# A change to a kernel

A Trainium2 kernel in raw Bass. Each change is traced through the code before it is run; then its result is given, and at the end why.

## The inputs

From the reference program:

~~~python
D_MODEL = 1024
BATCH = 1
SEQ = 1024
DEPTH = 2
DEC_BATCH = 1
DEC_SEQ = 32
PAST_LEN = 512
CHUNK = 64
N_EVEN = (DEPTH + 1) // 2
N_ODD = DEPTH // 2
SSM_WIDTH = D_MODEL // 2
SSM_GROUP = 16
SSM_GROUPS = SSM_WIDTH // SSM_GROUP
SSM_STATE = 64
DT_MIN = 1e-3
DT_MAX = 1e-1
HEAD_DIM = 64
N_HEADS = (D_MODEL // 2) // HEAD_DIM
N_KV_HEADS = 2
GQ = N_HEADS // N_KV_HEADS
WINDOW = 128
WINDOW_CHUNKS = WINDOW // CHUNK
ROPE_THETA = 10000.0
EVEN_IN = SSM_WIDTH + (N_HEADS + 2 * N_KV_HEADS) * HEAD_DIM
CONV_WIDTH = 3
N_MEM = 256
X_HEADS = 4
X_HEAD_DIM = D_MODEL // X_HEADS
D_FF = 2816
EPS = 1e-6
NEG = -1e30
kernel_name = 'hybrid_s5_swa_shortconv_stream_step'
F32 = jnp.float32
~~~

The reference program's inputs, by name, type and shape:

~~~text
x_prompt: float32 [1, 1024, 1024]
x_sample: float32 [1, 32, 1024]
mem_prompt: float32 [1, 256, 1024]
cache_win_k: float32 [1, 1, 128, 2, 64]
cache_win_v: float32 [1, 1, 128, 2, 64]
state_ssm_re: float32 [1, 1, 32, 64]
state_ssm_im: float32 [1, 1, 32, 64]
state_conv_mix: float32 [1, 1, 2, 1024]
state_conv_ffn: float32 [2, 1, 2, 2816]
cache_mem_k: float32 [2, 1, 256, 4, 256]
cache_mem_v: float32 [2, 1, 256, 4, 256]
norm_mix: float32 [2, 1024]
norm_xattn: float32 [2, 1024]
norm_ffn: float32 [2, 1024]
norm_final: float32 [1024]
w_in_even: float32 [1, 1024, 1280]
w_out_even: float32 [1, 1024, 1024]
ssm_a_re: float32 [1, 32, 64]
ssm_a_im: float32 [1, 32, 64]
ssm_log_dt: float32 [1, 32, 64]
ssm_b_re: float32 [1, 32, 64, 16]
ssm_b_im: float32 [1, 32, 64, 16]
ssm_c_re: float32 [1, 32, 16, 64]
ssm_c_im: float32 [1, 32, 16, 64]
ssm_d: float32 [1, 32, 16]
w_glu: float32 [1, 512, 512]
attn_sinks: float32 [1, 8]
w_in_odd: float32 [1, 1024, 3072]
conv_mix_w: float32 [1, 3, 1024]
w_out_odd: float32 [1, 1024, 1024]
xattn_wq: float32 [2, 1024, 1024]
xattn_wkv: float32 [2, 1024, 2048]
xattn_wo: float32 [2, 1024, 1024]
ffn_w_up: float32 [2, 1024, 5632]
ffn_conv_w: float32 [2, 3, 2816]
ffn_w_down: float32 [2, 2816, 1024]
~~~

## The kernel

This version passes the check below. Parts that the changes do not touch are left out, as marked.

~~~python
from contextlib import ExitStack
import numpy as np
import concourse.bass as bass
from concourse import mybir
F32, F32R, I32 = mybir.dt.float32, mybir.dt.float32r, mybir.dt.int32
ALU = mybir.AluOpType
ACT = mybir.ActivationFunctionType
AX = mybir.AxisListType
P = 128
D, KT = 1024, 8
SEQ, DEC = 1024, 32
NCH, CW = 3, 352
# ... lines 13 to 17 left out
CK, NCK = 8, SEQ // 8
# ... lines 19 to 45 left out
A_OPS = ("A11", "S1", "S2", "A12", "S3", "A21", "A22", "S4")
SLOTS = {"g": dict(A11=0, S1=1, S2=2, A12=3, S3=1, A21=2, A22=0, S4=1),
         "v": dict(A11=3, S1=2, S2=1, A12=0, S3=2, A21=1, A22=3, S4=2)}
D_SLOTS = {"g": (3, 2, 1, 0), "v": (0, 1, 2, 3)}
# ... lines 50 to 56 stand in the diff
        self.sem, self.n = sem, len(names)
        self.k = {x: start + before * len(names) + i + 1 for i, x in enumerate(names)}
    def at(self, name, i=0):
        return self.sem, i * self.n + self.k[name]
GAIN = {"inp": "g_mix0", "x0": "g_x0", "f0": "g_f0", "c1": "g_mix1", "x1": "g_x1", "f1": "g_f1", "fin": "g_fin"}
QSLOT = {"k": 0, "q0": 1, "q1": 0, "q2": 1, "q3": 0}
ADDS = {"out": 32, "x0": 32, "f0": 88, "c1": 32, "x1": 32, "f1": 88}
# ... lines 64 to 69 left out
def build(nc, a):
    with ExitStack() as ctx:
# ... lines 72 to 148 left out
        VB = put("VB", [P, 11, P])
# ... lines 150 to 166 left out
        HR, HI = put("HR", [P, 16, CC + 1]), put("HI", [P, 16, CC + 1])
# ... lines 168 to 171 left out
        S1, S2 = put("S1", [P, 16, NCK + DEC // CK]), put("S2", [P, 16, NCK + DEC // CK])
# ... lines 173 to 197 left out
        def slot_hi(x):
            return WH[:, x // 2, (x % 2) * 512:(x % 2) * 512 + 512]
        def slot_lo(x):
            return WL[:, x // 2, (x % 2) * 512:(x % 2) * 512 + 512]
# ... lines 202 to 205 left out
        def down_raw(h, x="v"):
            return ((WR[:, 0, :], WR[:, 1, :]) if x == "g" else (LNV[:, 0:BLK], RA[:]))[h // 2].rearrange("p (k c) -> p k c", k=2)[:, :, (h % 2) * 256:(h % 2) * 256 + 256]
        def as_down(x):
            return x.rearrange("p (k c) -> p k c", k=2)
        def early_t4(k):
            return LNV[:, k * CW:(k + 1) * CW] if k < 3 else RA[:, 0:CW]
        def gcol(e, c):
            return GF[:, e, 2 + c * CW:2 + (c + 1) * CW]
        def tapc(e, c):
            return TAPF[:, e, c * CW:(c + 1) * CW]
# ... lines 216 to 252 left out
        for q in NORMS:
            n_act[q] = Steps(sem(f"norm_{q}_act"), [s + str(m) for m in range(KT) for s in ({"inp": ["sq", "hi"], "fin": ["sq"]}.get(q, ["sq", "hi"]))])
            if q == "fin":
                n_act[q] = Steps(n_act[q].sem, [f"sq{j}" for j in range(NCH * KT)])
# ... lines 257 to 260 left out
        add = {q: sem(f"add_{q}") for q in ADDS}
# ... lines 262 to 271 left out
        ivec = Steps(sem("inp_vec"), names)
        iact = Steps(sem("inp_act"), [x + s for x in INP for s in {"u": "PS", "V": "ab"}.get(x[0], "")])
        zeroed, tm_made = sem("mixer_zeroed"), sem("tm_made")
        mix_ld, uj_out, ug_in = sem("mix_loads"), sem("u_to_dram"), sem("u_by_group")
        aa_act = Steps(sem("scores_act"), [f"exp{h}" for h in range(8)] + ["esink"])
        aa_vec = Steps(sem("scores_vec"), ["s0", "s1", "s2", "s3", "max", "maxs", "neg", "ds"])
        aa_pe = Steps(sem("scores_pe"), ["S0", "S1", "S2", "S3"])
        ab_act = Steps(sem("values_act"), [f"sc{h}" for h in range(8)] + ["PTa", "PTb", "YB"])
        ab_vec = Steps(sem("values_vec"), ["sum", "rec", "PTc", "PTd"])
        ab_pe = Steps(sem("values_pe"), ["PTa", "PTb", "PTc", "PTd", "PV"])
# ... lines 282 to 288 left out
        glu_act = Steps(sem("glu_act"), [f"bh{j}" for j in four] + [s + str(j) for j in four for s in ("gp", "gs", "gh")]
                        + [s + str(j) for j in four for s in ("sig", "hi")])
        glu_vec = Steps(sem("glu_vec"), [f"bl{j}" for j in four] + [f"gl{j}" for j in four]
# ... lines 292 to 295 left out
        for l in (0, 1):
# ... lines 297 to 301 left out
            xv[l] = Steps(sem(f"x{l}_vec"), ["ql0", "ql1s", "ql1a", "ql1b"] + skew([("nm", 0), ("rc", 1), ("pn", 1), ("pl", 3)], 12,
                                                                 {6: "ols", 10: "ola"}, "olb") + ["olc"])
            xa[l] = Steps(sem(f"x{l}_act"), ["kh", "vh", "qh0", "qh1s", "qh1a", "qh1b"]
                          + skew([("ex", 0), ("ph", 2)], 11, {5: "ohs", 9: "oha"}, "ohb") + ["ohc"])
            last = ["pl8", "ola", "olb", "olc"]
            xvl[l] = Steps(xv[l].sem, [x for x in xv[l].k if x not in last] + last)
            last = ["ph8", "oha", "ohb", "ohc"]
            xal[l] = Steps(xa[l].sem, [x for x in xa[l].k if x not in last] + last)
            xp[l] = Steps(sem(f"x{l}_pe"), skew([("S", 0), ("T", 2)], 11, {4: "Vs", 8: "Va"}, "Vb") + ["Vc"])
            xk[l] = Steps(sem(f"x{l}_pool"), ["kl", "vl"])
            xc[l] = sem(f"x{l}_query_chunks")
            xq[l] = sem(f"x{l}_first_chunks")
            xe[l] = Steps(sem(f"x{l}_queries"), [f"e{j}" for j in range(2 * NCH)])
# ... lines 315 to 317 left out
        fv, fa, fp, fhi, flo, fraw, ft_raw, ft_hi, ft_lo = {}, {}, {}, {}, {}, {}, {}, {}, {}
        halves = ["D0", "D1", "D2", "D3"]
        f_sems = {x: sem("ffn_" + x) for x in ("first_vec", "first_act", "products", "vec", "act", "half_hi", "half_lo")}
        f_raw = [sem(f"ffn_raw_{x}") for x in ("gate0", "gate1", "first", "second")]
        f_sums, f_sums_hi, f_sums_lo = sem("ffn_sums"), sem("ffn_sums_hi"), sem("ffn_sums_lo")
        made = ("sumS1", "A11", "S1", "sumS2", "S2", "A12", "sumS3", "S3", "A21", "A22", "sumS4", "S4")
        for l in (0, 1):
            fv0[l] = Steps(f_sems["first_vec"], ["prompt0", "gate0", "w0", "st0", "a0", "b0", "c0", "sp0", "sm0", "hid0", "prompt1", "gate1", "lo0",
                                                 "w1", "st1", "a1", "b1", "c1", "sp1", "sm1", "hid1", "lo1"], l)
            fa0[l] = Steps(f_sems["first_act"], [s + str(e) for e in (0, 1) for s in ("silu", "smp", "na", "nb", "hi")], l)
            fz[l] = sem(f"f{l}_zeroed")
            fp[l] = Steps(f_sems["products"], ["g" + x for x in PRODUCTS] + [f"d{o}" for o in range(KT)] + ["v" + x for x in PRODUCTS], 10 * l, 114 * l)
            vec = (["gU2", "gx0p", "gx0", "gU3", "gC22", "gr22", "gC11", "gx1p", "gx1", "gC12", "gr12", "gC21", "gr21"]
                   + [s + str(e) for e in (0, 1) for s in ("w", "st", "a", "b", "c")] + ["sp0", "sm0", "sp1", "sm1", "vU2", "vx0", "vU3", "vC22"])
            vec_end = ["vm22", "vC11", "vx1", "vC12", "hid0", "vC21", "hid1", "lo0", "lo1"]
            vec_tail = ["vm22", "vC11", "lo02", "vx1", "lo11", "lo00", "vC12", "hid0", "lo12", "vC21", "hid1", "lo01", "lo10"]
            fv[l] = Steps(f_sems["vec"], vec + vec_end, 10 * l, 4 * l)
            fvt[l] = Steps(f_sems["vec"], vec + vec_tail, 0, fv[l].at("gU2", 9)[1] - 1)
            scal = ["gs1"] + [s + str(e) for e in (0, 1) for s in ("silu", "smp", "na", "nb")] + ["vs1"]
            fa[l] = Steps(f_sems["act"], scal + ["hi0", "hi1"], 10 * l, 4 * l)
# ... lines 338 to 360 stand in the diff
            j = {"g": 0, "v": 2}[x]
            return past(fraw["c"][j + second], 16 * craw[x].k[tag])
        steps = []
        taps = [[f"{x}{e}" for x in ("w", "st", "a", "b", "c")] for e in (0, 1)]
        for g in range(4):
            if g == 0:
                early = [x + "0" for x in ("ccp", "ccs", "cqp", "cqs", "zzp", "zzq", "zzs")] + taps[0] + ["sp0", "sm0"]
                early += [x + "1" for x in ("ccp", "ccs", "cqp", "cqs", "zzp", "zzq", "zzs")] + ["w1", "st1", "a1"]
            else:
                early = ["C" + x for x in ("U2", "x0p", "x0", "U3", "C22", "r22", "C11", "x1p", "x1", "C12", "r12", "C21", "r21")]
# ... lines 371 to 377 stand in the diff
                early += ["Bm22", "BC11", "lo02", "Bx1", "lo11", "lo00", "BC12", "hid0", "lo12", "BC21", "hid1", "lo01", "lo10"]
            steps += [f"{g}{x}" for x in early]
        cv = Steps(sem("c1_vec"), steps)
        steps = []
# ... lines 382 to 388 stand in the diff
        st_out = {q: sem(f"{q}_state_out") for q in ("f0", "c1", "f1")}
        outs = sem("outputs")
        fin, last_tile = sem("fin_y"), sem("last_tiles")
# ... lines 392 to 394 left out
        def _(dv):
# ... lines 396 to 476 left out
            def norm_lo(q, m):
                dv.wait_ge(*n_act[q].at(f"hi{m}"))
# ... lines 479 to 552 left out
                mark["C"] = do(dv.tensor_scalar(T2[:], T2[:], -1.0, None, ALU.mult))
# ... lines 554 to 719 left out
            for j in range(4):
# ... lines 721 to 723 left out
                dv.wait_ge(*glu_act.at(f"hi{j}"))
# ... lines 725 to 814 left out
            def conv_taps(s, e, wname, width, sname, i, filled, between=None, tiles=(GF, TAPF, FWF), f=None, tag=""):
# ... lines 816 to 822 left out
                dv.wait_ge(*s.at(filled, i))
# ... lines 824 to 836 left out
            def ffn(l, nxt):
# ... lines 838 to 842 left out
                def scale(s, e, i, made):
                    dv.wait_ge(*made)
                    dv.tensor_tensor(TAPF[:, e, 0:SEQ], TAPF[:, e, 0:SEQ], RSTD[:, 0:SEQ], ALU.mult).then_inc(s.sem, 1)
                    dv.tensor_tensor(TAPF[:, e, S0:TW], SMP[:, e, :], RSTD[:, S0:TW], ALU.mult).then_inc(s.sem, 1)
# ... lines 847 to 879 left out
                def low_piece(e, c, made):
                    dv.wait_ge(*made)
                    dv.tensor_tensor(chunk(HL[:, e, :], c), tapc(e, c), chunk(HH[:, e, :], c).bitcast(F32), ALU.subtract).then_inc(v.sem, 1)
                def group(g, last=False):
                    i = g - 1
                    def op(name, out, in0, in1, how, *needs):
                        for n in needs:
                            dv.wait_ge(*n)
                        dv.tensor_tensor(out, in0, in1, how).then_inc(v.sem, 1)
# ... lines 889 to 906 left out
                    def down_add(m):
                        dv.wait_ge(*te.at(f"d{m}", i))
                        if not first:
                            dv.wait_ge(add[q], g * 8 + (m - 15))
                        dv.tensor_tensor(tiled(X[:, m, :]), tiled(X[:, m, :]), pset(m % 2), ALU.add).then_inc(add[q], 1)
# ... lines 912 to 954 left out
            def final():
                def scale(c, o):
                    if o == 0:
                        dv.wait_ge(n_rs["fin"], 2 * c + 2)
                    x = token_chunk(X[:, o, :], c)
                    dv.scalar_tensor_tensor(out=x, in0=x, scalar=col("g_fin", o), in1=chunk(RSTD, c), op0=ALU.mult, op1=ALU.mult).then_inc(fin, 1)
# ... lines 961 to 973 left out
            def conv(nxt):
# ... lines 975 to 979 left out
                def op(out, in0, in1, how, *needs):
                    for n in needs:
                        dv.wait_ge(*n)
                    dv.tensor_tensor(out, in0, in1, how).then_inc(v.sem, 1)
# ... lines 984 to 988 left out
                def scale(g, e):
                    op(TAPF[:, e, 0:SEQ], TAPF[:, e, 0:SEQ], RSTD[:, 0:SEQ], ALU.mult, ac.at(f"{g}smp{e}"), v.at(f"{g}c{e}"))
                    op(TAPF[:, e, S0:TW], SMP[:, e, :], RSTD[:, S0:TW], ALU.mult)
                def taps(g, e, filled, between=None):
                    conv_taps(v, e, "cm_w", KT, "cm_s", 0, filled, between, tiles=tiles, f=g * 2 + e, tag=str(g))
# ... lines 994 to 1029 left out
                def down_add(g, m):
                    dv.wait_ge(*te.at(f"{g}d{m}"))
                    if g > 1:
                        dv.wait_ge(add[q], g * 8 + (m - 15))
                    dv.tensor_tensor(tiled(X[:, m, :]), tiled(X[:, m, :]), pset(m % 2), ALU.add).then_inc(add[q], 1)
                def second_pair(g):
# ... lines 1036 to 1038 left out
                    op(GF[:, 0, 2 + 2 * CW:2 + SEQ], b["x0"][:, 0:SEQ - 2 * CW], GF[:, 0, 2 + 2 * CW:2 + SEQ], ALU.mult, te.at(x + "X0"), v.at(f"{g}cqs1"))
                    op(samples(0), b["x0"][:, CW - DEC:CW], samples(0), ALU.mult)
                    op(tapc(1, 0), tapc(0, 0), b["b2"], ALU.add, te.at(x + "P7"))
                    op(tapc(1, 1), tapc(1, 0), b["b3"], ALU.subtract, v.at(x + "U3"))
                    op(gcol(1, 1), tapc(1, 1), gcol(1, 1), ALU.mult, v.at(x + "C22"))
                    op(gcol(0, 0), b["b1"], gcol(0, 0), ALU.mult, te.at(x + "P2"))
                    op(GF[:, 1, 2 + 2 * CW:2 + SEQ], b["x1"][:, 0:SEQ - 2 * CW], GF[:, 1, 2 + 2 * CW:2 + SEQ], ALU.mult, te.at(x + "X1"))
                    op(samples(1), b["x1"][:, CW - DEC:CW], samples(1), ALU.mult)
                    op(tapc(0, 1), tapc(0, 1), b["b3"], ALU.subtract, te.at(x + "P3"))
                    op(gcol(0, 1), tapc(0, 1), gcol(0, 1), ALU.mult, v.at(x + "C12"))
                    def last_piece(k):
# ... lines 1050 to 1055 stand in the diff
                    dv.tensor_tensor(HL[:, e, :], TAPF[:, e, 0:TW], HH[:, e, :].bitcast(F32), ALU.subtract).then_inc(v.sem, 1)
                def low_piece(e, c, made):
                    dv.wait_ge(*made)
                    dv.tensor_tensor(chunk(HL[:, e, :], c), tapc(e, c), chunk(HH[:, e, :], c).bitcast(F32), ALU.subtract).then_inc(v.sem, 1)
# ... lines 1060 to 1075 stand in the diff
                        low_piece(0, 2, ac.at("3hi02"))
                    op(tapc(1, 2), b["x1"], tapc(1, 2), ALU.mult, te.at(x + "X1"))
                    if g == 3:
                        low_piece(1, 1, ac.at("3hi11"))
                        low_piece(0, 0, ac.at("3hi00"))
                    op(gcol(0, 1), gcol(0, 1), b["b3"], ALU.subtract, te.at(x + "P3"))
                    op(tapc(0, 1), gcol(0, 1), tapc(0, 1), ALU.mult, v.at(x + "C12"))
                    if g == 3:
                        low_piece(1, 2, ac.at("3hi12"))
                    op(gcol(1, 0), gcol(1, 0), b["b4"], ALU.add, te.at(x + "P4"))
                    op(tapc(1, 0), gcol(1, 0), tapc(1, 0), ALU.mult, v.at(x + "C21"))
# ... lines 1087 to 1094 left out
                taps(0, 0, "0zzs0")
                scale(0, 0)
                plain(1)
# ... lines 1098 to 1110 stand in the diff
            cross(0, "out", "f0")
            ffn(0, "c1")
            conv("x1")
            cross(1, "c1", "f1")
# ... lines 1115 to 1117 left out
        def _(pe):
# ... lines 1119 to 1372 left out
            def cross(l):
# ... lines 1374 to 1456 left out
                def queries(nb):
                    for s in (0, 1):
                        pe.wait_ge(w_lo, nb + (s + 1))
                        pe.wait_ge(add["out" if l == 0 else "c1"], 31 + s)
# ... lines 1461 to 1493 left out
            def a_tile(n, s, ps, free, wait_x=None, rest=None):
                pe.wait_ge(w_lo, n + 1)
                pe.wait_ge(*free)
# ... lines 1497 to 1507 left out
            def ffn(l):
# ... lines 1509 to 1515 left out
                def product(x, name, op, bank, start, stop):
                    out, slot = PS[:, bank, 0:CW], SLOTS[x][op]
# ... lines 1518 to 1524 left out
                def third_chunk(x, ops, bank, i):
                    out = PS[:, bank, 0:CW]
                    for h, op in enumerate(ops):
                        pe.wait_ge(*lo.at(x + op, i))
                        slot = SLOTS[x][op]
# ... lines 1530 to 1534 left out
                def group(g):
                    i = g - 1
                    first = isinstance(g, int) and g == 1
                    def pair(x, banks):
                        for name, op, bank, start, stop in (("P1", "A11", "b1", True, True), ("P5", "S1", "b3", True, True), ("P6", "S2", "b2", True, True),
# ... lines 1540 to 1542 left out
                            if x == "g":
                                if first:
# ... lines 1545 to 1548 left out
                                    if name in ("P5", "P6", "P7", "P4"):
                                        pe.wait_ge(*past(ft_lo[l], {"P5": 4, "P6": 5, "P7": 6, "P4": 8}[name]))
                                elif name in ("P1", "P6", "X0", "X1"):
                                    pe.wait_ge(*v.at({"P1": "vU3", "P6": "vx0", "X0": "vx1", "X1": "vC21"}[name], i - 1))
# ... lines 1553 to 1559 left out
                            if name == "P2":
                                pe.wait_ge(*ac.at(x + "s1", i))
                            if name == "P3":
                                pe.wait_ge(*v.at(x + "C22", i))
# ... lines 1564 to 1569 left out
                    pe.wait_ge(*(v0.at("lo1") if first else v.at("lo1", i - 1)))
                    for o in range(KT):
                        if o % 2 == 0:
                            pe.wait_ge(*lo.at(f"D{o // 2}", i))
# ... lines 1574 to 1577 left out
                        slot = D_SLOTS["g"][o // 2]
# ... lines 1579 to 1654 left out
            def conv():
# ... lines 1656 to 1660 left out
                def product(x, name, op, bank, start, stop):
                    slot = SLOTS[MIXER_SLOTS[x]][op]
# ... lines 1663 to 1671 left out
                def third_chunk(x, ops, bank):
                    out = PS[:, BANKS[MIXER_BANKS[x]][bank], 0:CW]
                    for h, op in enumerate(ops):
                        pe.wait_ge(*lo.at(x + op))
                        slot = SLOTS[MIXER_SLOTS[x]][op]
# ... lines 1677 to 1681 left out
                def pair(x, free):
                    def at(name):
                        if name in free:
                            pe.wait_ge(*free[name])
                        if x == "0B" and name in ("P5", "P6", "P7", "P4"):
                            pe.wait_ge(*past(ft_lo["c"], {"P5": 4, "P6": 5, "P7": 6, "P4": 8}[name]))
                    at("P1")
                    product(x, "P1", "A11", "b1", True, True)
                    at("P5")
                    product(x, "P5", "S1", "b3", True, True)
                    at("P6")
                    product(x, "P6", "S2", "b2", True, True)
                    at("X0")
                    third_chunk(x, ("A11", "A12"), "x0")
                    at("P7")
                    pe.wait_ge(*v.at(x + "U2"))
                    product(x, "P7", "S3", "b2", False, True)
                    pe.wait_ge(*ac.at(x + "s1"))
                    product(x, "P2", "A12", "b1", False, True)
                    at("X1")
                    third_chunk(x, ("A21", "A22"), "x1")
                    pe.wait_ge(*v.at(x + "C22"))
                    product(x, "P3", "S4", "b3", False, True)
                    at("P4")
                    product(x, "P4", "A22", "b4", True, True)
                def down(g):
                    for o in range(KT):
# ... lines 1709 to 1718 stand in the diff
                                mm = mms(PS[:, 3 * (o % 2) + c, 0:CW], slot_hi(slot)[:, w], slot_lo(slot)[:, w], chunk(HH[:, k, :], c), chunk(HL[:, k, :], c),
                                         k == 0, k == 1)
                        mm.then_inc(te.sem, 1)
                pair("0B", {"P6": v.at("0ccs1"), "P4": v.at("0zzs1")})
# ... lines 1723 to 1732 stand in the diff
            conv()
            cross(1)
            ffn(1)
        @block.sync
        def _(sp):
# ... lines 1738 to 1767 left out
            def ffn_stream(l, skipped):
# ... lines 1769 to 1775 left out
                def group(g, more):
# ... lines 1777 to 1787 left out
                    sp.wait_ge(*lo.at("D1", i))
                    sp.dma_start(LNV[:, 0:BLK], block(g, 3)).then_inc(raw[2][0], 16)
                    sp.wait_ge(*lo.at("D3", i))
# ... lines 1791 to 1798 left out
            def mixer_stream():
# ... lines 1800 to 1803 left out
                def load(x, half, block):
                    buf = (WR[:, half, :] if x == "g" else LNV[:, 0:BLK] if half == 0 else RA[:])
                    sp.dma_start(buf, a["w"][r + block]).then_inc(fraw["c"][2 * (x == "v") + half][0], 16)
# ... lines 1807 to 1809 left out
                load("g", 0, 2)
                sp.wait_ge(w_lo, n + 4)
                load("g", 1, 5)
                for g in (1, 2, 3):
                    b = 8 * g - 2
                    x, y = MIXER_SLOTS[f"{g}C"], MIXER_SLOTS[f"{g}V"]
                    if g == 1:
                        sp.wait_ge(*past(ft_lo["c"], 8))
                    else:
                        sp.wait_ge(*lo.at(f"{g - 1}VS4"))
# ... lines 1820 to 1834 stand in the diff
            stream(N0["inp"] + 2, N0["outb"] + 2)
            sp.wait_ge(tile_done, T0["outb"])
            sp.wait_ge(rot_out, 32)
            for t, nm in ((TMR, "tm"), (ER, "er"), (EI, "ei")):
                if nm == "tm":
                    sp.wait_ge(*ivec.at("rot_q3"))
                    sp.wait_ge(par_vec, mark["C"])
# ... lines 1842 to 1879 left out
        def _(pool):
# ... lines 1881 to 1892 left out
            def blocks(upto):
                lo, hi = done[0] // 2, upto // 2
# ... lines 1895 to 1910 left out
            for t, lo, w, so in parts:
                hr, hi = HR[:, t, lo:lo + w], HI[:, t, lo:lo + w]
                er, ei = ER[:, t, 1:w + 1], EI[:, t, 1:w + 1]
                s1, s2 = S1[:, t, so:so + w], S2[:, t, so:so + w]
# ... lines 1915 to 1920 left out
            for x, (t, lo, w, so) in enumerate(parts[1:] + parts[:1]):
                pool.wait_ge(ssm_scan, 2 + 16 * min(x + 1, 4))
                hr, hi = HR[:, t, lo:lo + w], HI[:, t, lo:lo + w]
                er, ei = ER[:, t, 1:w + 1], EI[:, t, 1:w + 1]
                s1, s2 = S1[:, t, so:so + w], S2[:, t, so:so + w]
# ... lines 1926 to 1951 left out
            def ffn_blocks(l):
                n, hi, lo, raw, te = N0[f"f{l}"], fhi[l], flo[l], fraw[l], fp[l]
                def half_low(x, op, i):
                    pool.wait_ge(*hi.at(x + op, i))
                    slot = SLOTS[x][op]
                    pool.tensor_tensor(slot_lo(slot), raw_of(x, op), slot_hi(slot).bitcast(F32), ALU.subtract).then_inc(lo.sem, 1)
                def down_low(h, i):
                    pool.wait_ge(*hi.at(f"D{h}", i))
                    pool.tensor_tensor(as_down(slot_lo(D_SLOTS["g"][h])), down_raw(h), as_down(slot_hi(D_SLOTS["g"][h])).bitcast(F32), ALU.subtract).then_inc(lo.sem, 1)
                def weight_sum(x, op, u, w, how, i):
                    pool.tensor_tensor(raw_of(x, op), raw_of(x, u), raw_of(x, w), how).then_inc(lo.sem, 1)
                def early_operands(x, i, count, between=None):
                    pool.wait_ge(*past(raw[1 if x == "g" else 3], count))
                    weight_sum(x, "S1", "A21", "A22", ALU.add, i)
                    half_low(x, "A11", i)
                    half_low(x, "S1", i)
                    pool.wait_ge(*lo.at(x + "S1", i))
                    weight_sum(x, "S2", "S1", "A11", ALU.subtract, i)
                    if between:
                        between()
                    half_low(x, "S2", i)
                    half_low(x, "A12", i)
                def late_operands(x, i, third=True):
                    if third:
                        pool.wait_ge(*lo.at(x + "A12", i))
                        weight_sum(x, "S3", "A11", "A21", ALU.subtract, i)
                        half_low(x, "S3", i)
                    half_low(x, "A21", i)
                    half_low(x, "A22", i)
                    weight_sum(x, "S4", "S2", "A12", ALU.subtract, i)
                    half_low(x, "S4", i)
# ... lines 1983 to 2022 left out
            def mixer_blocks():
                n, hi, lo = N0["c1"], fhi["c"], flo["c"]
                def half_low(x, op):
                    pool.wait_ge(*hi.at(x + op))
                    m = MIXER_SLOTS[x]
                    slot = SLOTS[m][op]
                    pool.tensor_tensor(slot_lo(slot), raw_of(m, op), slot_hi(slot).bitcast(F32), ALU.subtract).then_inc(lo.sem, 1)
# ... lines 2030 to 2032 left out
                def early_operands(x):
                    pool.wait_ge(*mixer_raw(MIXER_SLOTS[x], x, 1))
                    weight_sum(x, "S1", "A21", "A22", ALU.add)
                    half_low(x, "A11")
                    half_low(x, "S1")
                    pool.wait_ge(*lo.at(x + "S1"))
                    weight_sum(x, "S2", "S1", "A11", ALU.subtract)
                    half_low(x, "S2")
                    half_low(x, "A12")
                def third_operand(x):
                    pool.wait_ge(*lo.at(x + "A12"))
                    weight_sum(x, "S3", "A11", "A21", ALU.subtract)
                    half_low(x, "S3")
                def late_operands(x):
                    half_low(x, "A21")
                    half_low(x, "A22")
                    weight_sum(x, "S4", "S2", "A12", ALU.subtract)
# ... lines 2050 to 2057 stand in the diff
                pool.wait_ge(*past(ft_hi["c"], 8))
                pool.tensor_tensor(TR[:, 0], TR[:, 0], TR[:, 2], ALU.subtract).then_inc(ft_lo["c"][0], 1)
                pool.wait_ge(*past(ft_hi["c"], 12))
                pool.wait_ge(*past(ft_lo["c"], 1))
# ... lines 2062 to 2071 left out
                early_operands("0B")
                third_operand("0B")
                pool.wait_ge(*past(ft_hi["c"], 17))
                for k0, k1 in ((0, 3), (3, 4)):
                    src = LNV[:].rearrange("p (k c) -> p k c", k=3) if k0 == 0 else RA[:, 0:CW].unsqueeze(1)
# ... lines 2077 to 2088 stand in the diff
                lo_block(n + 4, 0)
                lo_block(n + 5, 1)
            def last_sums():
                for c in range(NCH):
# ... lines 2093 to 2097 left out
            for ph, nxt in (("out", "x0"), ("x0", "f0"), ("f0", "c1"), ("c1", "x1"), ("x1", "f1"), ("f1", "fin")):
# ... lines 2099 to 2118 left out
        def _(act):
# ... lines 2120 to 2125 left out
            def norm_tile(q, m, x_final):
                act.wait_ge(*x_final)
                if q == "inp":
                    act.activation(SQN[:, m, :], XR[:, m, :], ACT.Square).then_inc(n_act[q].sem, 1)
                    act.activation(XH[:, m, :], XR[:, m, :], ACT.Copy, scale=col(GAIN[q], m)).then_inc(n_act[q].sem, 1)
# ... lines 2131 to 2135 left out
                if q != "fin":
                    act.activation(XH[:, m, :], X[:, m, :], ACT.Copy, scale=col(GAIN[q], m)).then_inc(n_act[q].sem, 1)
            def rstd(q):
                for c in range(NCH):
                    act.wait_ge(n_tot[q], c + 1)
                    act.activation(chunk(LNV[:], c), PS[:, 6 + c % 2, 0:CW], ACT.Ln, bias=EPSC[:], scale=1.0 / D).then_inc(n_rs[q], 1)
                act.wait_ge(n_rs[q], 3)
                for c in range(NCH):
                    act.activation(chunk(RSTD[:], c), chunk(LNV[:], c), ACT.Exp, scale=-0.5).then_inc(n_rs[q], 1)
# ... lines 2145 to 2199 left out
            act.dma_start(VB[:, 9, :], a["past_v"]).then_inc(mix_ld, 16)
            n = N0["inp"]
            for j, x in enumerate(INP):
# ... lines 2203 to 2208 left out
                if x == "VT":
# ... lines 2210 to 2212 left out
                    act.activation(VB[:, 1:9, :].rearrange("p (b s) c -> p b (s c)", b=2), PS[:, 3 * s:3 * s + 2, :], ACT.Copy).then_inc(iact.sem, 1)
                    act.activation(VB[0:DEC, 10, :], PS[0:DEC, 3 * s + 2, 0:P], ACT.Copy).then_inc(iact.sem, 1)
# ... lines 2215 to 2222 left out
                if x == "Rq0":
                    act.wait_ge(par_vec, mark["C"])
# ... lines 2225 to 2260 left out
            def att(k, s, nq=P, values=True, scores=True):
# ... lines 2262 to 2278 left out
                if scores:
# ... lines 2280 to 2282 left out
                    for h in range(8):
                        act.activation(SB[0:nq, s, h, :], SB[0:nq, s, h, :], ACT.Copy, scale=SMX[0:nq, s, 48 + h:49 + h]).then_inc(ab_act.sem, 1)
# ... lines 2285 to 2416 left out
            def ffn(l, nxt):
                q, v, ac, te, lo, hi, raw = f"f{l}", fv[l], fa[l], fp[l], flo[l], fhi[l], fraw[l]
                v0, ac0 = fv0[l], fa0[l]
                n, t0 = N0[q], T0[q]
                def gated(s, g, e, made):
                    act.wait_ge(*made)
                    act.activation(TAPF[:, e, 0:SEQ], TAPF[:, e, 0:SEQ], ACT.Silu).then_inc(s.sem, 1)
                    act.activation(SMP[:, e, :], TAPF[:, e, S0 + 2:TW + 2], ACT.Silu).then_inc(s.sem, 1)
                    new_states(s, g, e, GF, STG)
# ... lines 2426 to 2428 left out
                def high_piece(e, c, made):
                    act.wait_ge(*made)
                    act.activation(chunk(HH[:, e, :], c), tapc(e, c), ACT.Copy).then_inc(ac.sem, 1)
                def half_high(x, op, i, *needs):
                    for need in needs:
                        act.wait_ge(*need)
                    act.activation(slot_hi(SLOTS[x][op]), raw_of(x, op), ACT.Copy).then_inc(hi.sem, 1)
                def down_high(h, i, *needs):
                    for need in needs:
                        act.wait_ge(*need)
                    act.activation(as_down(slot_hi(D_SLOTS["g"][h])), down_raw(h), ACT.Copy).then_inc(hi.sem, 1)
# ... lines 2440 to 2442 left out
                for j, h, c in ((2, 0, 1), (0, 0, 0), (1, 4, 1)):
                    for k in range(4):
                        act.activation(TR[:, j, k, :], chunk(X[:, h + k, :], c), ACT.Copy, scale=col(GAIN[q], h + k)).then_inc(ft_hi[l][0], 1)
# ... lines 2446 to 2462 left out
                def group(g, more):
                    i = g - 1
                    def first_product(x, bank, needs):
                        act.wait_ge(*te.at(x + "P1", i))
                        for need in needs:
                            act.wait_ge(*need)
                        act.activation(gcol(0, 0), PS[:, bank, 0:CW], ACT.Copy).then_inc(ac.sem, 1)
                    def late_operands(x):
                        half_high(x, "S3", i, te.at(x + "P5", i), lo.at(x + "sumS3", i))
                        half_high(x, "A21", i, te.at(x + "P6", i))
                        half_high(x, "A22", i, te.at(x + "X0", i))
                        half_high(x, "S4", i, te.at(x + "P7", i), lo.at(x + "sumS4", i))
# ... lines 2475 to 2512 left out
                act.wait_ge(*ac.at("nb1", 9))
# ... lines 2514 to 2519 left out
            def final():
                def root(c):
                    act.wait_ge(n_tot["fin"], c + 1)
                    act.activation(chunk(LNV[:], c), PS[:, 6 + c % 2, 0:CW], ACT.Ln, bias=EPSC[:], scale=1.0 / D).then_inc(n_rs["fin"], 1)
                    act.wait_ge(n_rs["fin"], 2 * c + 1)
                    act.activation(chunk(RSTD[:], c), chunk(LNV[:], c), ACT.Exp, scale=-0.5).then_inc(n_rs["fin"], 1)
# ... lines 2526 to 2536 left out
            def conv(nxt):
                q, v, ac, te, lo, hi = "c1", cv, ca, fp["c"], flo["c"], fhi["c"]
                n, t0 = N0[q], T0[q]
                def gated(g, e):
                    act.wait_ge(*v.at(f"{g}c{e}"))
                    act.activation(SMP[:, e, :], TAPF[:, e, S0 + 2:TW + 2], ACT.Copy).then_inc(ac.sem, 1)
                    new_states(ac, g, e)
# ... lines 2544 to 2546 left out
                def high_piece(e, c, made):
                    act.wait_ge(*made)
                    act.activation(chunk(HH[:, e, :], c), tapc(e, c), ACT.Copy).then_inc(ac.sem, 1)
                def half_high(x, op, *needs):
                    for need in needs:
                        act.wait_ge(*need)
                    m = MIXER_SLOTS[x]
                    act.activation(slot_hi(SLOTS[m][op]), raw_of(m, op), ACT.Copy).then_inc(hi.sem, 1)
# ... lines 2555 to 2562 stand in the diff
                        act.wait_ge(*need)
                    act.activation(out, PS[:, BANKS[MIXER_BANKS[x]]["b1"], 0:CW], ACT.Copy).then_inc(ac.sem, 1)
                def early_operands(x, free):
                    half_high(x, "A11", mixer_raw(MIXER_SLOTS[x], x, 0), free[0])
                    half_high(x, "S1", lo.at(x + "sumS1"), free[1])
                    half_high(x, "S2", lo.at(x + "sumS2"), free[2])
                    half_high(x, "A12", free[3])
                def behind(x):
                    return [te.at(x + y) for y in ("P2", "X1", "P3", "P4")]
                def late_operands(x):
                    half_high(x, "S3", te.at(x + "P5"), lo.at(x + "sumS3"))
                    half_high(x, "A21", te.at(x + "P6"))
                    half_high(x, "A22", te.at(x + "X0"))
                    half_high(x, "S4", te.at(x + "P7"), lo.at(x + "sumS4"))
# ... lines 2577 to 2579 left out
                for j, h, c in ((2, 0, 1), (0, 0, 0), (1, 4, 1)):
                    for k in range(4):
                        act.activation(TR[:, j, k, :], chunk(X[:, h + k, :], c), ACT.Copy, scale=col(GAIN[q], h + k)).then_inc(ft_hi["c"][0], 1)
# ... lines 2583 to 2588 left out
                gated(0, 0)
                half_high("0B", "A11", mixer_raw("g", "0B", 0), (tile_done, t0 + 3))
                half_high("0B", "S1", lo.at("0BsumS1"))
                half_high("0B", "S2", lo.at("0BsumS2"), (tile_done, t0 + 4))
                half_high("0B", "A12")
                act.wait_ge(*past(ft_raw["c"], 4))
                act.activation(XH[:, 0:3, CW:2 * CW], LNV[:].rearrange("p (k c) -> p k c", k=3), ACT.Copy).then_inc(ft_hi["c"][0], 1)
# ... lines 2596 to 2608 stand in the diff
                        high(g, 0)
                        high(g, 1)
                    else:
                        high_piece(0, 2, v.at("3Bx0"))
# ... lines 2613 to 2618 left out
                        high_piece(1, 0, v.at("3hid1"))
                        act.wait_ge(*te.at("3BP4"))
                        hi_block(n + 5, 1)
                third_pair(0)
# ... lines 2623 to 2638 stand in the diff
                act.wait_ge(st_out["c1"], 16)
            cross(0, "f0")
            ffn(0, "c1")
            conv("x1")
# ... lines 2643 to 2645 left out
def _layout(i):
# ... lines 2647 to 2653 left out
    pair = np.array([h * 64 + d for j in range(4) for h in (j, j + 4) for d in range(64)])
# ... lines 2655 to 2779 left out
~~~

## The check

Each version is built for the chip and then run in the instruction-level simulator with its race detector on. The run must end, and the outputs must be finite and agree with the reference within bounds. A version can fail by a data race, a semaphore race, a deadlock, NaN or inf, wrong values, a read of memory that it has not written, or a refusal by the build. The simulator fills memory that was never written with NaN and refuses most reads of bytes that still belong to an earlier tile.

## Change 1, to the kernel above

~~~diff
--- before.py
+++ after.py
@@ -50,7 +50,7 @@
 BANKS = {"g": dict(b1=0, b2=1, x0=2, x1=3, b3=4, b4=5), "v": dict(b1=6, b3=7, b2=0, x0=1, x1=2, b4=3)}
 MIXER_PAIRS = ("0B", "1C", "1V", "1B", "2C", "2V", "2B", "3C", "3V", "3B")
 MIXER_SLOTS = {x: "gv"[j % 2] for j, x in enumerate(MIXER_PAIRS)}
-MIXER_BANKS = {x: "v" if x[1] == "B" else "g" for x in MIXER_PAIRS}
+MIXER_BANKS = {x: "g" if x[1] == "C" else "v" for x in MIXER_PAIRS}
 PRODUCTS = ("P1", "P5", "P6", "X0", "P7", "P2", "X1", "P3", "P4")
 class Steps:
     def __init__(self, sem, names, before=0, start=0):
@@ -338,23 +338,23 @@
             fat[l] = Steps(f_sems["act"], scal + ["hi02", "hi11", "hi00", "hi12", "hi01", "hi10"], 0, fa[l].at("gs1", 9)[1] - 1)
             fhi[l] = Steps(f_sems["half_hi"], ["g" + x for x in A_OPS] + halves + ["v" + x for x in A_OPS], 10 * l, 92 * l)
             flo[l] = Steps(f_sems["half_lo"], ["g" + x for x in made] + halves + ["v" + x for x in made], 10 * l, 132 * l)
-            fraw[l] = [(f_raw[j], l * (272, 272, 416, 416)[j]) for j in range(4)]
+            fraw[l] = [(f_raw[j], l * (256, 256, 432, 432)[j]) for j in range(4)]
             ft_raw[l], ft_hi[l], ft_lo[l] = (f_sums, 8 * l), (f_sums_hi, 34 * l), (f_sums_lo, 16 * l)
         mixer = []
         for g in range(4):
             if g:
-                mixer += [f"{g}C{x}" for x in PRODUCTS] + [f"{g}d{o}" for o in range(KT)] + [f"{g}V{x}" for x in PRODUCTS]
+                mixer += [f"{g}C{x}" for x in PRODUCTS] + [f"{g}V{x}" for x in PRODUCTS] + [f"{g}d{o}" for o in range(KT)]
             mixer += [f"{g}B{x}" for x in PRODUCTS]
         fp["c"] = Steps(f_sems["products"], mixer, 0, 260)
         highs, lows = [], []
         for x in MIXER_PAIRS:
             highs += [x + y for y in A_OPS]
             lows += [x + y for y in made]
-            if x[1] == "C":
+            if x[1] == "V":
                 highs += [f"{x[0]}D{h}" for h in range(4)]
                 lows += [f"{x[0]}D{h}" for h in range(4)]
         fhi["c"], flo["c"] = Steps(f_sems["half_hi"], highs, 0, fhi[0].n * 10), Steps(f_sems["half_lo"], lows, 0, flo[0].n * 10)
-        craw = {"g": Steps(f_raw[0], ["0B", "1D", "1V", "2C", "2B", "3D", "3V"]), "v": Steps(f_raw[2], ["1C", "1B", "2D", "2V", "3C", "3B"])}
+        craw = {"g": Steps(f_raw[0], ["0B", "1V", "2C", "2D", "2B", "3V"]), "v": Steps(f_raw[2], ["1C", "1D", "1B", "2V", "3C", "3D", "3B"])}
         fraw["c"] = [(f_raw[j], (160, 160, 320, 320)[j]) for j in range(4)]
         ft_raw["c"], ft_hi["c"], ft_lo["c"] = (f_sums, 4), (f_sums_hi, 17), (f_sums_lo, 8)
         def mixer_raw(x, tag, second):
@@ -371,7 +371,7 @@
                 early += ["cqp0", "cqs0", "cqp1", "cqs1"]
                 early += ["V" + x for x in ("U2", "x0p", "x0", "U3", "C22", "m22", "C11", "x1p", "x1", "C12", "m12")] + ["w0", "st0", "a0", "VC21", "Vm21", "b0", "c0"]
                 early += ["w1", "st1", "a1"]
-            early += ["BU2", "b1", "c1", "BU3", "BC22"] + (["sp0", "sm0"] if g else []) + ["Bx0", "sp1", "sm1"]
+            early += ["b1", "c1"] + (["sp0", "sm0"] if g else []) + ["sp1", "sm1", "BU2", "Bx0", "BU3", "BC22"]
             if g < 3:
                 early += ["Bm22", "BC11", "Bx1", "BC12", "hid0", "BC21", "hid1", "lo0", "lo1"]
             else:
@@ -382,7 +382,7 @@
         for g in range(4):
             if g:
                 steps += [f"{g}Cs1", f"{g}Vs1"]
-            steps += [f"{g}{x}" for x in ("smp0", "na0", "nb0", "Bs1", "smp1", "na1", "nb1")]
+            steps += [f"{g}{x}" for x in (("smp0", "na0", "nb0", "smp1", "na1", "nb1", "Bs1") if g else ("smp0", "na0", "nb0", "Bs1", "smp1", "na1", "nb1"))]
             steps += [f"3hi{x}" for x in ("02", "11", "00", "12", "01", "10")] if g == 3 else [f"{g}hi0", f"{g}hi1"]
         ca = Steps(sem("c1_act"), steps)
         cz = sem("c1_zeroed")
@@ -1050,6 +1050,8 @@
                         if k == 0:
                             op(tapc(1, 0), tapc(1, 0), b["b4"], ALU.add, te.at(x + "P4"))
                             op(gcol(1, 0), tapc(1, 0), gcol(1, 0), ALU.mult, v.at(x + "C21"))
+                        else:
+                            down_add(g, 0)
                     taps(g, 0, f"{g}Vm12", last_piece)
                 def low(g, e, made):
                     dv.wait_ge(*made)
@@ -1060,16 +1062,21 @@
                 def third_pair(g, filled):
                     x = f"{g}B"
                     b = banks(x)
-                    def between(k):
-                        if k == 0:
-                            op(gcol(0, 1), gcol(0, 0), b["b2"], ALU.add, te.at(x + "P6"), ac.at(x + "s1"))
-                    taps(g, 1, filled, between)
+                    if g:
+                        taps(g, 1, filled, lambda k: down_add(g, 1 + k))
+                        scale(g, 0)
+                        for m in range(3, 6):
+                            down_add(g, m)
+                        scale(g, 1)
+                        for m in (6, 7):
+                            down_add(g, m)
+                    else:
+                        taps(g, 1, filled)
+                        scale(g, 1)
+                    op(gcol(0, 1), gcol(0, 0), b["b2"], ALU.add, te.at(x + "P6"), ac.at(x + "s1"))
+                    op(tapc(0, 2), b["x0"], tapc(0, 2), ALU.mult, te.at(x + "X0"), v.at(f"{g}sm0"))
                     op(gcol(1, 0), gcol(0, 0), b["b2"], ALU.add, te.at(x + "P7"), v.at(f"{g}c1"))
                     op(gcol(1, 1), gcol(1, 0), b["b3"], ALU.subtract, v.at(x + "U3"))
-                    if g:
-                        scale(g, 0)
-                    op(tapc(0, 2), b["x0"], tapc(0, 2), ALU.mult, te.at(x + "X0"), v.at(f"{g}sm0"))
-                    scale(g, 1)
                     op(tapc(1, 1), gcol(1, 1), tapc(1, 1), ALU.mult, v.at(f"{g}sm1"), ac.at(f"{g}nb1"))
                     op(tapc(0, 0), b["b1"], tapc(0, 0), ALU.mult, te.at(x + "P2"))
                     if g == 3:
@@ -1098,13 +1105,8 @@
                 third_pair(0, "0zzs1")
                 for g in (1, 2, 3):
                     first_pair(g)
-                    down_add(g, 0)
                     again(g, 0, v.at(f"{g}Cr12"))
-                    down_add(g, 1)
-                    down_add(g, 2)
                     again(g, 1, v.at(f"{g}Cr21"))
-                    for m in range(3, KT):
-                        down_add(g, m)
                     second_pair(g)
                     third_pair(g, f"{g}Vm21")
                 last_adds(q, t0 + 5, nxt)
@@ -1709,10 +1711,10 @@
                         if o % 2 == 0:
                             pe.wait_ge(*lo.at(f"{g}D{o // 2}"))
                         if o < 2:
-                            pe.wait_ge(*v.at(f"{g}C" + ("C11", "C21")[o]))
+                            pe.wait_ge(*v.at(f"{g}V" + ("x1", "C21")[o]))
                         else:
                             pe.wait_ge(add[q], g * 8 + (o - 9))
-                        slot = D_SLOTS[MIXER_SLOTS[f"{g}C"]][o // 2]
+                        slot = D_SLOTS[MIXER_SLOTS[f"{g}V"]][o // 2]
                         for k in range(2):
                             w = slice(k * 256 + (o % 2) * P, k * 256 + (o % 2) * P + P)
                             for c in range(NCH):
@@ -1723,10 +1725,10 @@
                 for g in (1, 2, 3):
                     p = g - 1
                     pair(f"{g}C", {"P1": v.at(f"{p}BU3"), "P6": v.at(f"{p}Bx0"), "X0": v.at(f"{p}Bx1"), "X1": v.at(f"{p}BC21")})
+                    pair(f"{g}V", {"P6": v.at(f"{g}CC11"), "P4": v.at(f"{g}Cx1")})
                     pe.wait_ge(*v.at(f"{p}lo1"))
                     down(g)
-                    pair(f"{g}V", {"P1": (add[q], 8 * g - 1), "P5": (add[q], 8 * g)})
-                    pair(f"{g}B", {"P6": v.at(f"{g}VC11"), "P4": v.at(f"{g}Vx1")})
+                    pair(f"{g}B", {"P6": (add[q], 8 * g - 1), "P4": (add[q], 8 * g)})
                 tail_down(n + 4, q, 23, v.at("3lo00"), v.at("3lo12"), v.at("3BC21"), v.at("3lo01"), v.at("3lo10"))
             cross(0)
             ffn(0)
@@ -1820,15 +1822,15 @@
                     load(x, 0, b)
                     load(x, 1, b + 5)
                     sp.wait_ge(*lo.at(f"{g - 1}BS4"))
-                    load(y, 0, b + 1)
-                    load(y, 1, b + 2)
+                    load(y, 0, b + 3)
+                    load(y, 1, b + 6)
                     sp.wait_ge(*lo.at(f"{g}CS4"))
+                    load(x, 0, b + 1)
+                    load(x, 1, b + 2)
+                    sp.wait_ge(*lo.at(f"{g}D1"))
                     load(x, 0, b + 4)
+                    sp.wait_ge(*lo.at(f"{g}D3"))
                     load(x, 1, b + 7)
-                    sp.wait_ge(*lo.at(f"{g}D1"))
-                    load(y, 0, b + 3)
-                    sp.wait_ge(*lo.at(f"{g}D3"))
-                    load(y, 1, b + 6)
                 sp.wait_ge(*lo.at("3VS4"))
                 for s in (0, 1):
                     sp.dma_start(WR[:, s, :], a["w"][r + 30 + s]).then_inc(w_raw[s], 16)
@@ -2050,8 +2052,8 @@
                     half_low(x, "S4")
                 def down_low(g, h):
                     pool.wait_ge(*hi.at(f"{g}D{h}"))
-                    slot = D_SLOTS[MIXER_SLOTS[f"{g}C"]][h]
-                    pool.tensor_tensor(as_down(slot_lo(slot)), down_raw(h, MIXER_SLOTS[f"{g}V"]), as_down(slot_hi(slot)).bitcast(F32), ALU.subtract).then_inc(lo.sem, 1)
+                    slot = D_SLOTS[MIXER_SLOTS[f"{g}V"]][h]
+                    pool.tensor_tensor(as_down(slot_lo(slot)), down_raw(h, MIXER_SLOTS[f"{g}B"]), as_down(slot_hi(slot)).bitcast(F32), ALU.subtract).then_inc(lo.sem, 1)
                 def token_low(j, h):
                     pool.wait_ge(*past(ft_hi["c"], h))
                     pool.tensor_tensor(TL[:, j], TR[:, j], TH[:, j].bitcast(F32), ALU.subtract).then_inc(ft_lo["c"][0], 1)
@@ -2077,12 +2079,10 @@
                     pool.tensor_tensor(XL[:, k0:k1, CW:2 * CW], src, XH[:, k0:k1, CW:2 * CW].bitcast(F32), ALU.subtract).then_inc(ft_lo["c"][0], 1)
                 late_operands("0B")
                 for g in (1, 2, 3):
-                    early_operands(f"{g}C")
-                    third_operand(f"{g}C")
-                    late_operands(f"{g}C")
-                    for h in range(4):
-                        down_low(g, h)
-                    for x in "VB":
+                    for x in "CVB":
+                        if x == "B":
+                            for h in range(4):
+                                down_low(g, h)
                         early_operands(f"{g}{x}")
                         third_operand(f"{g}{x}")
                         late_operands(f"{g}{x}")
@@ -2555,8 +2555,8 @@
                 def down_high(g, h, *needs):
                     for need in needs:
                         act.wait_ge(*need)
-                    slot = D_SLOTS[MIXER_SLOTS[f"{g}C"]][h]
-                    act.activation(as_down(slot_hi(slot)), down_raw(h, MIXER_SLOTS[f"{g}V"]), ACT.Copy).then_inc(hi.sem, 1)
+                    slot = D_SLOTS[MIXER_SLOTS[f"{g}V"]][h]
+                    act.activation(as_down(slot_hi(slot)), down_raw(h, MIXER_SLOTS[f"{g}B"]), ACT.Copy).then_inc(hi.sem, 1)
                 def first_product(x, out, *needs):
                     act.wait_ge(*te.at(x + "P1"))
                     for need in needs:
@@ -2596,13 +2596,12 @@
                 act.activation(XH[:, 3, CW:2 * CW], RA[:, 0:CW], ACT.Copy).then_inc(ft_hi["c"][0], 1)
                 def third_pair(g):
                     x = f"{g}B"
+                    first_product(x, gcol(0, 0))
                     half_high(x, "S3", te.at(x + "P5"), lo.at(x + "sumS3"))
-                    if g:
-                        gated(g, 0)
-                    first_product(x, gcol(0, 0))
                     half_high(x, "A21", te.at(x + "P6"))
                     half_high(x, "A22", te.at(x + "X0"))
-                    gated(g, 1)
+                    if g == 0:
+                        gated(0, 1)
                     half_high(x, "S4", te.at(x + "P7"), lo.at(x + "sumS4"))
                     if g < 3:
                         early_operands(f"{g + 1}C", behind(f"{g}B"))
@@ -2623,16 +2622,22 @@
                 for g in (1, 2, 3):
                     first_product(f"{g}C", gcol(0, 0), v.at(f"{g - 1}hid0"))
                     late_operands(f"{g}C")
-                    free = behind(f"{g}C")
-                    y = MIXER_SLOTS[f"{g}V"]
+                    early_operands(f"{g}V", behind(f"{g}C"))
+                    first_product(f"{g}V", tapc(0, 0), v.at(f"{g - 1}lo1"))
+                    late_operands(f"{g}V")
+                    free = behind(f"{g}V")
+                    y = MIXER_SLOTS[f"{g}B"]
                     down_high(g, 0, mixer_raw(y, f"{g}D", 0), free[0])
                     down_high(g, 1, free[1])
                     down_high(g, 2, mixer_raw(y, f"{g}D", 1), free[2])
                     down_high(g, 3, free[3])
-                    early_operands(f"{g}V", [te.at(f"{g}d{o}") for o in (1, 3, 5, 7)])
-                    first_product(f"{g}V", tapc(0, 0), v.at(f"{g - 1}lo1"))
-                    late_operands(f"{g}V")
-                    early_operands(f"{g}B", behind(f"{g}V"))
+                    free = [te.at(f"{g}d{o}") for o in (1, 3, 5, 7)]
+                    half_high(f"{g}B", "A11", mixer_raw(y, f"{g}B", 0), free[0])
+                    gated(g, 0)
+                    half_high(f"{g}B", "S1", lo.at(f"{g}BsumS1"), free[1])
+                    gated(g, 1)
+                    half_high(f"{g}B", "S2", lo.at(f"{g}BsumS2"), free[2])
+                    half_high(f"{g}B", "A12", free[3])
                     third_pair(g)
                 act.dma_start(a["st_c1"], STG[:, :, 0:KT]).then_inc(st_out["c1"], 16)
                 last_norm("c1", n + 4, t0 + 4, nxt)
~~~

### Trace

1. The hunks in order.
 - `MIXER_BANKS`: V pairs move from bank set "g" (0-5) to "v" (6, 7, 0, 1, 2, 3).
 - `fraw[l]` bases for layer 1 become 256/256/432/432; `fp["c"]` puts V products before `d0..d7`; `highs`/`lows` put D after V; `craw` is re-listed.
 - `cv` and `ca` lists for the third pair are reordered.
 - Vector: `down_add(g, 0)` enters `second_pair`'s `last_piece`; `third_pair` holds adds 1 to 7, and both scales come before the pair's operations.
 - TensorE: `down` follows V, and its waits and slots change.
 - Sync, pool and scalar: load order, down slots and the `gated` position change.

2. Are the raw counts right? `craw["g"]` now has 6 names and "v" has 7. Each name is one 16-count load on each half, so the mixer adds 96 on f_raw[0], f_raw[1] and 112 on f_raw[2], f_raw[3]. The old lists had 7 and 6, giving 112 and 96. The layer 1 bases were 160+112=272 and 320+96=416; they become 160+96=256 and 320+112=432. These agree.

3. Does the load order match `craw`? MIXER_SLOTS: 0B=g, 1C=v, 1V=g, 1B=v, 2C=g, 2V=v, 2B=g, 3C=v, 3V=g, 3B=v.
 - For g=1, x=v and y=g. The loads are x (1C), y (1V), x (1D), x (1B). For g=2, x=g and y=v: 2C on g, 2V on v, 2D on g, 2B on g. For g=3: 3C v, 3V g, 3D v, 3B v.
 - On g this gives 0B, 1V, 2C, 2D, 2B, 3V. On v it gives 1C, 1D, 1B, 2V, 3C, 3D, 3B. Both match.
 - `mixer_raw(y, f"{g}D", ..)` uses y = MIXER_SLOTS[gB], which equals x. That is the buffer loaded.
 - Blocks: C used b, b+5; D used b+1, b+2; V used b+3, b+6; B used b+4, b+7. V and D keep their blocks under the new order.

4. Are raw buffers free at each load? 1D overwrites 1C's raw after `lo.at("1CS4")`, the last pool read of it; S4's scalar read precedes it through `hi`. 1B half 0 waits on `D1`, and D0, D1 read half 0 (`h // 2`). Half 1 waits on `D3`. 1V on y waits for 0BS4. 2C waits on `1VS4`, and 2V waits on `1BS4`. All are closed. LNV and RA (v raw) were already mixer buffers.

5. Are the low and high slots free? Down slots now use MIXER_SLOTS[gV]: for g=1, "g" with D_SLOTS (3, 2, 1, 0).
 - `free = behind("1V")`, i.e. P2, X1, P3, P4. In SLOTS g, slot 3 is A12 (P2, then X0, which precedes P2), so slot 3 is free at P2. Slot 2 is A21 and S2 (P6, X1): free at X1. Slot 1 is S1, S3, S4: P3. Slot 0 is A11, A22: P4. With "v", D_SLOTS (0, 1, 2, 3): slot 0 is A12, 1 is S2/A21, 2 is S1/S3/S4, 3 is A11/A22. The same pattern holds.
 - B uses the other slot set? SLOTS[g] and SLOTS[v] index the same four slots. For g=1, B is "v": A11 in 3, S1 in 2, S2 in 1, A12 in 0. `free` is d1, d3, d5, d7; down slots from "g" are 3, 2, 1, 0 for outputs 0-1, 2-3, 4-5, 6-7. A match. V with x "g" after C "v": A11 in 0, S1 in 1, S2 in 2, A12 in 3. `behind(C)` under "v": P2 frees 0, X1 frees 1, P3 frees 2, P4 frees 3. A match. The next group's C after B is in the opposite set too.

6. Do the `hi` and `lo` lists match emission? The scalar engine emits C's A11..A12 early, S3, A21, A22, S4, then V's eight, then D0-3, then B's eight; `highs` has C, V, D, B. The pool emits C, V, D, B; `lows` agrees. Pool `early_operands("1B")` waits on mixer_raw, and the raw sums run in 1B's own order.

7. Does the scalar list `ca` match? For g>0: Cs1, Vs1, then `gated(g,0)` = smp0, na0, nb0, `gated(g,1)` = smp1, na1, nb1, then `first_product` = Bs1. The list is "smp0 na0 nb0 smp1 na1 nb1 Bs1". For g=0: `gated(0,0)` before, `first_product`, then `gated(0,1)`. The list is smp0.. Bs1 smp1... Both match. With g=0 `first_product` now precedes S3, but S3 waits only P5, which TensorE runs after P1; no cycle.

8. Does the vector list `cv` match? For g>0, after V: w1, st1, a1 from taps, b1, c1; then scale 0 gives sp0, sm0, scale 1 gives sp1, sm1, then BU2, Bx0, BU3, BC22. The list is "b1 c1 sp0 sm0 sp1 sm1 BU2 Bx0 BU3 BC22". The code after the scales issues BU2 (P6), Bx0, U3's `gcol(1,0)`, `gcol(1,1)`, and `tapc(1,1)`.
 - Naming: `gcol(0,1)=gcol(0,0)+b2` is U2; `tapc(0,2)*x0` is Bx0; `gcol(1,0)=gcol(0,0)+b2` at P7 is U3; `gcol(1,1)=gcol(1,0)-b3` needs v.at(BU3), so it is C22; `tapc(1,1)` is m22. The order matches.
 - For g=0: b1, c1 from taps, scale 1 sp1, sm1, then U2. sp0, sm0 came early. It matches.

9. Do `add` counts match the adds? Adds 0 in `last_piece` with k=1, then 1, 2 by `lambda k: down_add(g, 1 + k)` if `between` is called for k=0, 1; then 3, 4, 5 and 6, 7. That is eight in order. `conv_taps`' body is left out, but `last_piece(k)` names k==0 and an `else`, and the list places VC21, Vm21 between a0 and b0, consistent with calls for k = 0 and later. Is the number of calls two? The old `last_piece` had no `else`, so the printed lines do not settle a third call; the w, st, a, b, c sequence gives two gaps, a-b and b-c.

10. Can the scalar products and bank reads deadlock?
 - TensorE: `down(g)` waits D0, `1Vx1`, `1VC21` for o<2, then `add >= g*8+(o-9)`. For g=1, o=2: add>=1, i.e. add 0 done. Add numbering: group 0 contributes none, since `down_add(g, m)` in g=1 waits only for g>1 and group 1 yields 8. o=7: 6. That agrees with pset reuse by o%2.
 - `3*(o%2)+c` uses banks 0-2 and 3-5. Even o: banks 0, 1, 2 hold V's b2, x0, x1; odd: bank 3 holds V's b4, plus 4, 5.
 - o=0 waits `Vx1`. The V readers are: x0 reads at Vx0 parts before; b2 reads up to U3; x1's reader: the list has x1p and x1 (samples), so x1 closes bank 2. All precede in vector order. o=1 waits VC21: C21 is the add on b4, bank 3. Banks 4, 5 were C's b3, b4; C's reads finish earlier in vector order. Scalar's b1 of V is bank 6; not touched by down.

11. Do V's own bank claims hold? V: b1=6, b3=7, b2=0, x0=1, x1=2, b4=3. C: b1=0, b2=1, x0=2, x1=3, b3=4, b4=5. The wait set has `P6: CC11`, `P4: Cx1`.
 - P1 writes bank 6, P5 bank 7: previous reader is group p's B pair (b1=6, b3=7). C21 of p was awaited before C's X1, and B's last vector reads of bank 6 and 7 (C11, C12) precede C21 in order for the printed third pair. Closed.
 - P6 writes bank 0 = C's b1: C11 reads b1. Closed if C11 is its last reader, and `Cs1` scalar read precedes P2's V use. In the second pair P2's product follows s1, and C11 reads after P2. Closed. P6 into b2; X0 writes bank 1 = C's b2, last read at CU3, which precedes CC11. X1 writes bank 2 = C's x0, read at Cx0p, Cx0, earlier. P4 writes bank 3 = C's x1: Cx1. Closed.

12. B's banks: 6, 7, 0-3. Waits are `P6: add >= 8g-1`, `P4: add >= 8g`. P6 writes bank 0, last used by d6 (even); add of m=6 is the 8(g-1)+7 = 8g-1th. X0, X1 on 1, 2 follow. P4 on bank 3 needs d7: 8g. P1 on bank 6: V's b1, read by scalar Vs1 and by VC11; P5 on bank 7: V's b3, last read by VC12 (P3). TensorE passed `VC21` in `down`; C21 follows C11 and C12 in vector order. Closed. Does the add for d7 need a B product? Adds 1-7 precede BU2 on vector, and `taps(g,1,filled)` waits on Vm21, a vector value. `scale(g,0)` waits `smp0`, and smp0 comes from `gated(g,0)` after B's A11, which waits d1 and the raw B load.

13. Is there a cycle through that? `gated(g,0)` sits after `half_high(B, A11)` needing te d1, and raw B half 0 after lo D1. `half_high(B,"S1")` needs free[1]=d3 and lo sumS1; `gated(g,1)` follows it, and S2 and A12 later.
 - Vector: adds 0, 1, 2 come before scale 0; scale 0 needs smp0, which needs d1 (o=1 waits only VC21). Adds 1 and 2 need d1, d2. No block. Then adds 3, 4, 5 need d3, d4, d5; d3 needs add>=2, d5 needs add>=4. Scale 1 needs smp1, after S1's d3 and sumS1. sumS1 on pool: waits `mixer_raw(B, 1)`, the second half of B, loaded after `lo D3`, which needs hi D3 with P4 of V. All precede. No dependence on adds 6, 7. `smp1` needs c1 on vector, done before adds 3. d4 and later need lo D2, D3: fine.

14. `gated(g,0)` calls `new_states` and reads TAPF and GF; `smp0` waits `c0`, done in `second_pair`. In scale, `TAPF[:,e,0:SEQ]` is overwritten after `smp`. `gated`'s activation reads S0+2:TW+2, and `scale`'s second write follows the first write's waits, on smp and c. What does `new_states` read? Its body is left out; `tapc(1,1)` waits `nb1`, indicating it reads GF. The new U2 op writes `gcol(0,1)` and waits `Bs1`, which in `ca` follows nb0 and nb1; the old U2 waited on Bs1, after nb0 too. gcol(0,0) is written by `first_product` after nb0 on the same queue. gcol(1,0) is written at U3 after U2's wait Bs1>nb1. For g=0, Bs1 precedes nb1: U3 writes gcol(1,0) and C22 gcol(1,1) before the `nb1` wait at m22. The old order in g=0 was the same: U3 and C22 stood before `scale` and the m22 wait, with Bs1 ahead of gated(0,1) too. The question is whether `new_states(0,1)` reads gcol(1,0) or gcol(1,1).

15. States come from the last tokens (columns 1024 on), i.e. gcol(1,2) by CW=352: 2+704 onward. So gcol(1,0) and gcol(1,1) lie below 706, outside the prompt's final columns and decode region. No conflict is visible.

16. Does `first_product` write gcol(0,0) while vector still reads GF[0]? For g>0 it now waits only P1, with `needs` empty, as before; taps 0 must be done: scalar passed smp0 waiting c0 first. In group 0, `gated(0,0)` likewise ran before. gcol(0,1) is written by vector after its own taps.

17. Does `tapc(0,0)` for V's first product stay free? It waits `(p)lo1`, the old condition. HH, HL of p are read by `down(g)` now after V's pair; writers of HH in group g are `high(g,..)` after B products, which TensorE queues after down; `B` pair's P4 completes after down. `high(g,0)` needs hid0, after BC12, after P3. Closed. `hid` of g writes TAPF, not HH.

18. `down(g)` reads `lo1` of p: the wait moved behind V, still before `down`. But V's P1 result in `tapc(0,0)` waits lo1 and vector runs lo1 before group g. No cycle. The add semaphore bound `g*8+(m-15)` in `down_add` for g=2, m=0 is 1, i.e. X[m] from the earlier group; unaffected.

19. The riskiest new access is B's P6 and P4 into banks 0 and 3 behind the down adds; the add counts 8g-1 and 8g close it. The one unprinted point is the number of `between` calls, which the list's a-b-c pattern supports. No fault was found, so a pass is forecast.

Verdict before the run: it passes the check (chance of passing: 80 in 100).

### Result

The version failed with a data race.

~~~text
RaceCondition: Single-core race (core 0)
READ(GF_151) without proper synchronization with prior op WRITE(GF_151) which is DVE instruction #1307, but this READ is only synchronized with DVE instructions through #1306.
Prior Instruction I-2311 : DVE TensorTensor wait:S[c1_vec]>=31 out=[dt.float32@GF_151_set+1414:[[2120, 128], [1, 352]]] in=[dt.float32@GF_151_set+1062:[[2120, 128], [1, 352]], dt.float32@PS_set+3584:[[4096, 128], [1, 352]]] op=AluOpType.subtract  update:S[c1_vec]++1
Current Instruction I-2314 : DVE TensorTensor wait:S[c1_act]>=7 out=[dt.float32@TAPF_152_set+1410:[[2116, 128], [1, 352]]] in=[dt.float32@GF_151_set+1414:[[2120, 128], [1, 352]], dt.float32@TAPF_152_set+1410:[[2116, 128], [1, 352]]] op=AluOpType.mult  update:S[c1_vec]++1
~~~

## Trying a fix

The message names two vector operations of `third_pair(0)`. The prior one waits `c1_vec` >= 31, which is `0BU3`, and writes `gcol(1,1)`; it is step 32, `0BC22`. The current one waits `c1_act` >= 7, `0nb1`, and reads `gcol(1,1)` for `tapc(1,1)`. Its vector wait is `0sm1`. Before the change `scale(g, 1)` stood after the subtraction, so `sm1` was step 32 and its count covered `BC22`. Moving the scales first puts `0sm1` at 28 and `0BC22` at 32, so nothing waits for the subtraction. The line needs a wait on `BC22`, which, being later in the count, also covers `sm1`, `BU2`, `Bx0` and `BU3`. The later lines on `gcol(0,1)`, `gcol(1,0)` and `tapc(1,2)` relied on the same wait, so one edit at this place serves them in all four groups.

~~~diff
--- before.py
+++ after.py
@@ -1078,5 +1078,5 @@
                     op(gcol(1, 0), gcol(0, 0), b["b2"], ALU.add, te.at(x + "P7"), v.at(f"{g}c1"))
                     op(gcol(1, 1), gcol(1, 0), b["b3"], ALU.subtract, v.at(x + "U3"))
-                    op(tapc(1, 1), gcol(1, 1), tapc(1, 1), ALU.mult, v.at(f"{g}sm1"), ac.at(f"{g}nb1"))
+                    op(tapc(1, 1), gcol(1, 1), tapc(1, 1), ALU.mult, v.at(x + "C22"), ac.at(f"{g}nb1"))
                     op(tapc(0, 0), b["b1"], tapc(0, 0), ALU.mult, te.at(x + "P2"))
                     if g == 3:
~~~

The multiply now waits for count 32 in group 0 and for the matching count later. The awaited subtraction is earlier on the same queue and needs nothing from the multiply, so no cycle arises, and no count changes. The remaining risk lies in groups 1 to 3, which the first failure hid: the unprinted call points of `between`, and V's `P1`, which no longer waits for the adds. The printed lines show no further fault there, so a pass is likelier. Chance of passing: 80 in 100.

The patched version passed the check.

The run confirms that the wait on `BC22` ends the reported race and that no other fault shows in the simulator; the patched version was not run on a chip. The patch cures the fault and gives up no part of the change. Two phrases of the cause are wrong. "nothing waits for the subtraction": TensorE's `P3` does, by `pe.wait_ge(*v.at(x + "C22"))`; the multiply does not. "relied on the same wait": the later lines on `gcol(0,1)` and `gcol(1,0)` are also covered behind `P3`, and `tapc(1,2)`, since change 1, by the earlier wait on `BU3`.

## Why change 1 failed

The rule comes from the message. A Vector instruction that reads what an earlier Vector instruction wrote must be ordered behind that write's completion by a wait, its own or one it follows, or by an explicit drain; program order on the queue is not enough.

Before change 1 the multiply had that order by the placement of `scale(g, 1)`: in group 0 `BC22` counted 29 and `sm1` 32, so the wait on `sm1` covered the subtraction as well. The wait on `nb1` gives no such order, because `gated(g, 1)` follows `c1` and not C22.

The Trainium skill's VectorE page says the DRAIN does not make a same-engine read-after-write safe, so the hazard is real. Its measured stale reads have other shapes, and whether this 352-column read goes stale on a chip is not run.

The trace in hindsight. Step 8 is true in what it states but stopped short. It established that the list and the issue order agree ("The order matches"), yet identified `tapc(1,1)` as m22 without testing that its wait covers its input `gcol(1,1)`. Step 14 came nearest: "U3 and C22 stood before `scale` and the m22 wait". It used that fact only for scalar state reads and did not note that this placement made `v.at(f"{g}sm1")` stand in for C22.

The printed hunk shows it. In the removed list, `BC22` precedes `"sp1", "sm1"`; in the added list `"sp1", "sm1"` precede `"BU2", "Bx0", "BU3", "BC22"`. The reader instruction itself was unchanged, so it received no check of its own; the patched version changes only its wait. Step 7's "S3 waits only P5" is also inexact, because that `half_high` waits on `lo.at(x + "sumS3")` too; that slip has no part in this failure. Step 19 calls the number of `between` calls "The one unprinted point", which is false: step 14 itself rests on `new_states`, whose body is left out. The raw totals of step 2 hold.

To carry over. When a change reorders steps counted on one semaphore, recount every unchanged wait on that list and check that it still covers each operand its instruction reads, including those written earlier by the same Vector queue.
